# A change to a kernel

A Trainium2 kernel in raw Bass. Each change is traced through the code before it is run; then its result is given, and at the end why.

## The inputs

From the reference program:

~~~python
D_MODEL = 1024
BATCH = 1
SEQ = 256
DEPTH = 2
HEAD_DIM = 64
MIX_HALF = D_MODEL // 2
SGU_GROUPS = 4
SGU_WIDTH = MIX_HALF
SGU_GROUP_DIM = SGU_WIDTH // SGU_GROUPS
CHUNK = 128
DIFF_HEADS = MIX_HALF // (2 * HEAD_DIM)
DIFF_QK = DIFF_HEADS * 2 * HEAD_DIM
DIFF_V = DIFF_HEADS * 2 * HEAD_DIM
Q_BLOCK = 128
DIL_PAIRS = ((128, 1), (512, 4), (2048, 16))
DIL_GROUPS = len(DIL_PAIRS)
DIL_HEADS = MIX_HALF // HEAD_DIM
DIL_WIDTH = DIL_HEADS * HEAD_DIM
WIN_BLOCK = 128
CONV_WIDTH = MIX_HALF
CONV_K = 31
EVEN_IN = 2 * SGU_WIDTH + 2 * DIFF_QK + DIFF_V
ODD_IN = 2 * DIL_GROUPS * DIL_WIDTH + DIL_WIDTH + 2 * CONV_WIDTH
MIX_OUT = SGU_WIDTH + DIFF_V
N_EVEN = (DEPTH + 1) // 2
N_ODD = DEPTH // 2
N_EXPERTS = 16
N_EXPERT_GROUPS = 4
EXPERTS_PER_GROUP = N_EXPERTS // N_EXPERT_GROUPS
TOP_K = 2
EXPERT_FF = D_MODEL // 2
RMS_EPS = 1e-6
LN_EPS = 1e-5
kernel_name = 'hybrid_sgu_diffattn_dilated_conformer_moe'
~~~

The reference program's inputs, by name, type and shape:

~~~text
x: float32 [1, 256, 1024]
c: float32 [1, 1024]
norm1_g: float32 [2, 1024]
norm2_g: float32 [2, 1024]
ada_w: float32 [2, 1024, 6144]
ada_b: float32 [2, 6144]
ev_w_in: float32 [1, 1024, 2560]
ev_w_out: float32 [1, 1024, 1024]
sgu_ln_g: float32 [1, 512]
sgu_ln_b: float32 [1, 512]
sgu_w: float32 [1, 4, 128, 128]
sgu_b: float32 [1, 4, 128]
lam_q1: float32 [1, 64]
lam_k1: float32 [1, 64]
lam_q2: float32 [1, 64]
lam_k2: float32 [1, 64]
diff_subln_g: float32 [1, 128]
od_w_in: float32 [1, 1024, 4608]
od_w_out: float32 [1, 1024, 1024]
conv_w: float32 [1, 31, 512]
conv_b: float32 [1, 512]
conv_ln_g: float32 [1, 512]
conv_ln_b: float32 [1, 512]
router_w: float32 [1024, 16]
router_b: float32 [16]
moe_w_gu: float32 [2, 16, 1024, 1024]
moe_w_down: float32 [2, 16, 512, 1024]
final_g: float32 [1024]
~~~

## The kernel

This version passes the check below. Parts that the changes do not touch are left out, as marked.

~~~python
from contextlib import ExitStack
import concourse.bass as bass
from concourse import mybir
ALU = mybir.AluOpType
ACT = mybir.ActivationFunctionType
AX = mybir.AxisListType.X
F32 = mybir.dt.float32
F32R = mybir.dt.float32r
I32 = mybir.dt.int32
P = 128
D = 1024
KC = D // P
T = 2
PANELS = 7
POS = 16
SLOTS = 64
W = 512
# ... lines 18 to 21 left out
C_C, C_NG, C_ADAB, C_CONVB, C_CLG, C_CLB = 0, 8, 40, 136, 140, 144
C_CONVW = 148
C_SGUB = C_CONVW + 4 * TAPS
C_RW = C_SGUB + 4
C_ALL = C_RW + KC * 16
# ... lines 27 to 32 left out
DENSE = 10
# ... lines 34 to 104 left out
        self.slot = at % PANELS
        self.before = at // PANELS
        self.landed = 16 * (self.before + 1)
        self.done = self.before + 1
def pre_place(l, item):
    return Place(PRE_AT[l] + PRE[l].index(item))
# ... lines 111 to 114 left out
def body_place(l, item):
    return Place(BODY_AT[l] + BODY[l].index(item))
# ... lines 117 to 123 left out
NORM_ROOT = [1, 6, 7, 9, 10]
ATT_PE = ["S0 F T0 S2 T1 A0 A1 F T2 S4 T3 A2 A3 F T4 F T5 F A4 A5".split(),
# ... lines 126 to 132 stand in the diff
        h0 = 4 * j if t == 0 else 2 * (j - 2)
        return t, slice(h0, h0 + nh), nh, nk
# ... lines 135 to 138 left out
def trunk(nc, x, cols, rows, router_b, ada_w, ev_w_in, ev_w_out, sgu_w, od_w_in, od_w_out, w_gu, w_down,
          final_g, out):
    ctx = ExitStack()
    with ctx:
        def sb(name, shape, dt=F32):
            return ctx.enter_context(nc.sbuf_tensor(name, shape, dt))
        def sem(name):
            return ctx.enter_context(nc.semaphore(name))
        ring = sb("ring", [P, PANELS, KC * W])
        xs = sb("xs", [P, T, D])
        xh = sb("xh", [P, T, D])
        with nc.sbuf_tensor("hT_r", [P, KC * T * P], F32R) as hT_r:
            pass
        hT = sb("hT", [P, KC, T * P])
        gb = sb("gb", [P, 2, D])
        col = sb("col", [P, C_ALL])
        ident = sb("ident", [P, P])
        ones = sb("ones", [P, P])
# ... lines 157 to 161 left out
        HEAD, TAIL = 7168, 5632
# ... lines 163 to 165 left out
        mod = sb("mod", [P, 2, 48])
        modp = sb("modp", [P, 2, 16])
        table = sb("table", [P, 344])
        order = sb("order", [P, 16], I32)
        rb_row = sb("rb_row", [P, 16])
        with nc.sbuf_tensor("tail", [P, TAIL], F32) as tail:
            pass
        bank = [ctx.enter_context(nc.psum_tensor(f"bank{b}", [P, 512], F32)) for b in range(8)]
# ... lines 174 to 176 left out
        def view(off, *dims, base=scr):
            n = 1
            for d in dims:
                n *= d
            if base is scr and off >= HEAD:
                base, off = tail, off - HEAD
            v = base[:, off:off + n]
            if len(dims) == 2:
                v = v.rearrange("p (a b) -> p a b", a=dims[0])
            if len(dims) == 3:
                v = v.rearrange("p (a b c) -> p a b c", a=dims[0], b=dims[1])
            if len(dims) == 4:
                v = v.rearrange("p (a b c d) -> p a b c d", a=dims[0], b=dims[1], c=dims[2])
            return v
        sm = lambda off, *dims: view(off, *dims, base=small)
        cact = sm(0, 8)
        ssq, rms_t, rstd = sm(8, 2), sm(10, 2), sm(12, 2)
        shift = lambda l, s, c: mod[:, l, 24 * s + c:24 * s + c + 1]
        scale = lambda l, s, c: mod[:, l, 24 * s + 8 + c:24 * s + 9 + c]
        xshift = lambda l, c: modp[:, l, c:c + 1]
        xscale = lambda l, c: modp[:, l, 8 + c:9 + c]
        def fours(a):
            return a.rearrange("p (q c) -> p c q", c=4)
        def chunks4(a):
            return a.rearrange("p (c q) -> p c q", c=4)
# ... lines 202 to 219 left out
        lg = sm(424, 2, 16)
# ... lines 221 to 232 left out
        one2 = [sm(720 + 2 * k, 2) for k in range(6)]
# ... lines 234 to 247 left out
        qz = [view(0, 4, 256), view(3072, 4, 256)]
        wT, sgw = view(1024, 4, 128), view(3072, 4, 128)
# ... lines 250 to 256 stand in the diff
        glu = view(5120, 4, 286)
        conv = view(7168, 4, 256)
# ... lines 259 to 266 left out
        hT_all = hT[:, :, :].rearrange("p c n -> p (c n)")
        x_hi, x_lo = sb("x_hi", [P, T, D], F32R), sb("x_lo", [P, T, D], F32R)
# ... lines 269 to 286 left out
        room = view(181, 16, base=table)
        rover = view(197, 2, 16, base=table)
# ... lines 289 to 294 stand in the diff
        fgrow = gb[:, 0, :]
        front_done, half_in = sem("front_done"), sem("half_in")
        front_in = [sem("front_in0"), sem("front_in1")]
        panel_in = [sem(f"panel_in{s}") for s in range(PANELS)]
        panel_done = [sem(f"panel_done{s}") for s in range(PANELS)]
# ... lines 300 to 305 left out
        modp_full, modp_out = sem("modp_full"), sem("modp_out")
        acc_out, row_sum, rows_added = (sem(n) for n in ("acc_out", "row_sum", "rows_added"))
        late_out = sem("late_out")
        router_part, router_out, pick_step = (sem(n) for n in ("router_part", "router_out", "pick_step"))
        quarter, xh_dve = sem("quarter"), sem("xh_dve")
        part_ready, acc_ready, half_ready = (sem(n) for n in ("part_ready", "acc_ready", "half_ready"))
        ada_step = sem("ada_step")
        dve_step = sem("dve_step")
# ... lines 314 to 319 stand in the diff
        fill_dve = [sem("fill_dve0"), sem("fill_dve1")]
# ... lines 321 to 328 left out
        class_full, class_out, v_turned, merged, og_turned, out_half = (sem(n) for n in (
# ... lines 330 to 339 left out
        hi_ready, lo_ready = sem("hi_ready"), sem("lo_ready")
# ... lines 341 to 368 left out
        def emptied(l, f):
            mine = FILLS[l][f][1] in DVE_EMPTIES[l]
            n = sum((FILLS[l][g][1] in DVE_EMPTIES[l]) == mine for g in range(f + 1))
            return (fill_dve if mine else fill_act)[l], n
        def wait_fill(eng, l, f):
            pl = pre_place(l, FILLS[l][f][:2])
# ... lines 375 to 380 stand in the diff
            def load(pl, dst, src, wait):
                if wait:
                    sp.wait_ge(panel_done[pl.slot], pl.before)
                sp.dma_start(dst, src).then_inc(panel_in[pl.slot], 16)
# ... lines 385 to 404 left out
            def load_body(l):
                e = {k: k for k in range(NATURAL)}
                for at, (kind, k) in enumerate(BODY[l]):
                    if at == FRONT_AT[l]:
                        sp.wait_ge(turn_free, FRONT_FREE[l])
                        load_front(l, 0, 0)
                    if l == 1 and at == MERGED_AT:
                        sp.wait_ge(merged, 1)
                        for r in range(4):
                            for t in range(T):
# ... lines 415 to 422 stand in the diff
                        load_front(l, 1, e[NATURAL])
                    pl = body_place(l, (kind, k))
# ... lines 425 to 427 left out
                    if k not in e:
                        if k == NATURAL:
                            sp.wait_ge(order_ready, l + 1)
# ... lines 431 to 466 left out
        def _(pool):
# ... lines 468 to 479 left out
            for v in range(8):
                pool.memset(nslope[:, 0, v:v + 1], -(2.0 ** (-2 * (v // 2 + 1))))
                last = pool.memset(nslope[:, 1, v:v + 1], -(2.0 ** -(v + 1)))
# ... lines 483 to 490 left out
            pool.iota(idx, [[-1, 2 * P]], base=P + 256, channel_multiplier=1).then_inc(dist_i, 1)
# ... lines 492 to 497 left out
            pool.affine_select(out=dist[:, 1, :], in_=dist[:, 0, :], compare_op=ALU.is_ge, fill=BIG, base=0,
                               pattern=[[1, 2 * P]], channel_multiplier=-1).then_inc(dist_i, 1)
# ... lines 500 to 505 stand in the diff
                pool.tensor_tensor(to, of, minus_half.to_broadcast([P, of.shape[1]]), ALU.pow).then_inc(pow_done, 1)
            root(0)
# ... lines 508 to 517 left out
            pool.tensor_tensor(router_pick, ident[:, 0:16], ident[:, 32:48], ALU.add).then_inc(pick_step, 1)
            pool.wait_ge(pick_step, 1)
# ... lines 520 to 527 stand in the diff
        @block.tensor
        def _(pe):
            turn, misc = Turn(), Turn()
            def take(which):
                sems = turn_free if which is turn else misc_free
                if which.n:
                    pe.wait_ge(sems, which.value())
            def give(which, ins):
                ins.then_inc(turn_full if which is turn else misc_full, 1)
                which.tick()
            def transposes(blocks, which=None, rows_=P):
                which = which or turn
                b = bank[6] if which is turn else bank[7]
                take(which)
                for k, src in enumerate(blocks):
# ... lines 543 to 577 stand in the diff
                for _ in range(n):
                    pe.matmul(b[:, :], ident[:, :], ident[:, :].unsqueeze(1).to_broadcast([P, 4, P]),
                              start=True, stop=True)
            def ada_sum(acc, pl):
                take(misc)
                pe.wait_ge(panel_done[pl.slot], pl.done)
                ins = column_sums(bank[7], 0, acc, ones[:, 0:1])
                give(misc, ins)
            def column_sums(b, at, acc, one):
                for m in range(4):
                    for g in range(0, P, 32):
# ... lines 589 to 614 stand in the diff
                ins.then_inc(row_sum, 1)
# ... lines 616 to 639 left out
            def fill(l, f, cs=None):
# ... lines 641 to 645 left out
                cs = cs or range(4 * (f % 2), 4 * (f % 2) + 4)
                if f >= 4 and cs[0] == 0:
                    pe.wait_ge(*emptied(l, f - 4))
                    pe.wait_ge(*emptied(l, f - 3))
                x_part, w = (mixT if kind == "out" else hT), panel(pl.slot)
                if f % 2 == 0:
                    pe.wait_ge(panel_in[pl.slot], pl.landed)
                for c in cs:
                    if p == 0 and l == 0 and c < 4:
                        pe.wait_ge(hT_dve, c + 1)
# ... lines 656 to 665 stand in the diff
                                            start=(c == 0), stop=(c == KC - 1), skip_group_check=True)
# ... lines 667 to 671 left out
                if cs[-1] == KC - 1:
                    ins.then_inc(panel_done[pl.slot], 1)
            def attention(l, g, between):
                base = DENSE * l
# ... lines 676 to 770 left out
            def conv_part(j, *cs):
                pl, f = pre_place(1, ("out", j)), 18 + 2 * j
                w = panel(pl.slot)
                if cs[0] == 4:
# ... lines 775 to 778 left out
                    pe.wait_ge(panel_in[pl.slot], pl.landed)
# ... lines 780 to 783 left out
            def attended_T(t):
                pe.wait_ge(cout_ready, t + 1)
# ... lines 786 to 800 stand in the diff
                def late_rows(*js):
# ... lines 802 to 824 left out
                def out_part(j, t, *cs):
                    pl = pre_place(0, ("out", j))
                    pe.wait_ge(panel_in[pl.slot], pl.landed)
                    made = aout_ready if cs[0] < 4 else bout_ready
                    pe.wait_ge(turn_free, mixed[t, made])
                    if cs[0] == 4:
                        pe.wait_ge(*emptied(0, 6 + 2 * j + t))
                        if j == 0:
                            pe.wait_ge(late_out, t + 1)
                    for c in cs:
                        ins = pe.matmul(fill_bank(10 + 2 * j + t, 0)[:, :], mixT[:, c, t * P:(t + 1) * P],
                                        panel(pl.slot)[:, c, :], start=(c == 4), stop=(c == 3), skip_group_check=True)
                    if c == 3:
                        ins.then_inc(*((panel_done[pl.slot], 1) if t else (out_half, 1)))
# ... lines 839 to 867 left out
                out_part(0, 1, 4, 5, 6, 7)
# ... lines 869 to 876 stand in the diff
# ... lines 877 to 929 left out
                pe.wait_ge(*emptied(1, 17))
# ... lines 931 to 964 stand in the diff
                pe.matmul(bank[7][:, 16:32], tri[:, :], oh1[:, 1, :], start=False, stop=True)
                pe.matmul(bank[7][:, 32:48], ones[:, :], oh1[:, 0, :], start=True, stop=False)
# ... lines 967 to 974 stand in the diff
            def gather(b, ccs, slots, w):
                for c, cc in enumerate(ccs):
# ... lines 977 to 982 left out
            def gate_up(b, h, ws, first, last):
                r, done = SLOTS // len(ws), []
# ... lines 985 to 1021 left out
            def experts(l):
# ... lines 1023 to 1068 left out
                def result(b):
# ... lines 1070 to 1078 left out
                    done = down(to, actT[b % 2], ws, ccs)
# ... lines 1080 to 1098 left out
                def residual_in(k):
# ... lines 1100 to 1107 stand in the diff
                        over = pe.value_load(flag[0:1, l:l + 1])
# ... lines 1109 to 1161 left out
            for n in (0, 1):
                ada_row(n)
                keep_busy(1)
# ... lines 1165 to 1177 stand in the diff
        @block.scalar
        def _(act):
            turn = Turn()
            def turn_copy(dst, n):
                act.wait_ge(turn_full, turn.value(1))
                turn.tick()
                act.activation(dst, n, ACT.Copy).then_inc(turn_free, 1)
            def square(ph, k):
                t, j = (k % 2, k // 2) if ph % 2 else (k // 2, k % 2)
                to = view(2048 + W * k, W) if ph % 2 else xh[:, t, j * W:(j + 1) * W]
                of = xs[:, t, j * W:(j + 1) * W] if ph in (0, 1, 3) else bank[4 + k][:, :]
                return act.activation(to, of, ACT.Square, accum_out=ssq4[:, t, j:j + 1])
# ... lines 1190 to 1229 stand in the diff
                t, hs, nh, nk = att_fill(l, j)
# ... lines 1231 to 1236 left out
            def attention(l, g, between):
                base = DENSE * l
# ... lines 1239 to 1335 left out
            def odd():
# ... lines 1337 to 1356 left out
                for c in range(4):
                    act.activation(mixT[:, 4 + c, :], conv[:, c, :], ACT.Silu, scale=col[:, C_CLG + c:C_CLG + c + 1],
                                   bias=col[:, C_CLB + c:C_CLB + c + 1]).then_inc(dout_ready, 1)
# ... lines 1360 to 1364 left out
            def row_out(n):
                l, a = ROUTE_ROWS[n]
                pl = body_place(l, ("A", a))
# ... lines 1368 to 1380 stand in the diff
                    act.wait_ge(*((h_full, h_at(l, "H", g, n)) if k == 2 else (t_full, t_at(l, "H", g, n))))
                    w = width(g)
                    for c, cc in enumerate(chunks(g, n)):
                        ins = act.activation(hg_of[g][:, cc, 0:w], bank[k][:, c * w:(c + 1) * w], ACT.Identity,
                                             scale=xscale(l, cc), bias=xshift(l, cc))
                    ins.then_inc(y_free if k == 2 else t_free, 1)
                def turn_out(kind, n, dst, w):
                    act.wait_ge(t_full, t_at(l, kind, n))
                    act.activation(dst.rearrange("p a b -> p (a b)")[:, 0:w], bank[3][:, 0:w], ACT.Copy).then_inc(t_free, 1)
# ... lines 1390 to 1427 left out
            act.dma_start(xs[:, :, :], x.rearrange("(t p) d -> p t d", p=P)).then_inc(x_in, 16)
            act.wait_ge(cols_in, 16)
            act.wait_ge(consts, 4)
            act.activation(cact, col[:, C_C:C_C + 8], ACT.Silu).then_inc(cact_ready, 1)
            squares(0)
            for l in range(2):
                norm(2 * l)
# ... lines 1435 to 1444 stand in the diff
                overflow(l)
            act.wait_ge(pow_done, NORM_ROOT[4])
            act.wait_ge(fg_half, 1)
            act.activation(xh[:, 0, 0:W], xh[:, 0, 0:W], ACT.Copy, scale=rstd[:, 0:1]).then_inc(final_half, 1)
            act.wait_ge(final_half, 1)
            for t in range(T):
                act.wait_ge(final_ready, t + 1)
                act.dma_start(out[t * P:(t + 1) * P, :], xh[:, t, :]).then_inc(out_sem, 16)
            act.wait_ge(out_sem, 32)
        @block.vector
        def _(dve):
            misc = Turn()
            steps = [0]
            def step(ins):
                steps[0] += 1
                ins.then_inc(dve_step, 1)
                dve.wait_ge(dve_step, steps[0])
            def misc_in():
                dve.wait_ge(misc_full, misc.value(1))
                misc.tick()
# ... lines 1465 to 1503 left out
            def open_phase(ph):
                scale_up(ph // 2, ph % 2, range(8)).then_inc(x_ready, 1)
# ... lines 1506 to 1529 left out
            def rstd_of(ph):
                dve.wait_ge(ssq_ready, ph + 1)
                step(dve.tensor_tensor(ssq, ssq4[:, :, 0], ssq4[:, :, 1], ALU.add))
                dve.tensor_scalar(rms_t, ssq, 1.0 / D, RMS_EPS, ALU.mult, ALU.add).then_inc(pow_asked, 1)
            def tile_1(ph):
                dve.wait_ge(pow_done, NORM_ROOT[ph])
                for j in range(2):
# ... lines 1537 to 1565 stand in the diff
                if n >= 2 and (l == 0 or n >= 8):
# ... lines 1567 to 1674 left out
            def residual(l, f, k):
                j, t = k // 2, k % 2
                if t == 0:
                    dve.wait_ge(out_half, 2 * l + j + 1)
# ... lines 1679 to 1690 stand in the diff
                    o = R_LAM + 128 * k
                    step(dve.tensor_tensor(lam_p[:, k, :], row[:, o:o + 64], row[:, o + 64:o + 128], ALU.mult))
                dve.tensor_reduce(lam_t[:, 0:2], lam_p, AX, ALU.add).then_inc(lam_part, 1)
# ... lines 1694 to 1747 left out
                gates_out(0, (1,))
# ... lines 1749 to 1755 stand in the diff
                ada_acc(acc_odd[0], pre_place(1, ("ada", 4)))
                ada_acc(acc_odd[1], pre_place(1, ("ada", 5)))
# ... lines 1758 to 1838 left out
                dense_scores(5)
# ... lines 1840 to 1847 stand in the diff
                    ins = dve.scalar_tensor_tensor(out=tmp[:, t, :], in0=vals[:, t, :], scalar=one[:, t:t + 1],
                                                   in1=rev16[:, 0:width], op0=ALU.is_ge, op1=ALU.mult)
# ... lines 1850 to 1859 stand in the diff
                step(dve.reciprocal(one2[0], one2[0]))
# ... lines 1861 to 1865 left out
                dve.tensor_tensor(pair_sum, q4[:, :, :, 0], q4[:, :, :, 1], ALU.add).then_inc(misc_free, 1)
# ... lines 1867 to 1888 left out
# ... lines 1889 to 1906 stand in the diff
                step(dve.tensor_tensor(rg[:, 2:4, :], gates, one2[3].unsqueeze(2).to_broadcast([P, 2, 16]), ALU.mult))
                dve.tensor_copy(rg[:, 5, :], bank[7][:, 32:48]).then_inc(misc_free, 1)
                dve.wait_ge(misc_free, misc.n)
                dve.tensor_copy(rg[:, 4, :], no16)
# ... lines 1911 to 1916 stand in the diff
                step(dve.tensor_tensor(chosen, fuller.unsqueeze(1).to_broadcast([P, SORTED, SORTED]),
# ... lines 1918 to 1962 left out
                def activation(b):
                    dve.wait_ge(sil_ready, nth(l, b))
                    dve.tensor_tensor(act_t[b % 2], bank[b % 2][:, 256:512], sil[b % 2], ALU.mult).then_inc(act_ready, 1)
# ... lines 1966 to 2072 left out
            scale_up(0, 0, range(4, 8)).then_inc(x_ready, 1)
            dve.wait_ge(turn_full, 1)
# ... lines 2075 to 2082 stand in the diff
            over = experts(0)
            dve.wait_ge(tail_free, 3)
            overflow(0, over)
            tail_rstd(2)
# ... lines 2087 to 2094 stand in the diff
            overflow(1, over)
            tail_rstd(4)
            dve.wait_ge(fg_in, 16)
            dve.tensor_tensor(xh[:, 0, 0:W], bank[4][:, :], fgrow[:, 0:W], ALU.mult).then_inc(fg_half, 1)
            dve.wait_ge(pow_done, NORM_ROOT[4])
# ... lines 2100 to 2135 left out
~~~

## The check

Each version is built for the chip and then run in the instruction-level simulator with its race detector on. The run must end, and the outputs must be finite and agree with the reference within bounds. A version can fail by a data race, a semaphore race, a deadlock, NaN or inf, wrong values, a read of memory that it has not written, or a refusal by the build. The simulator fills memory that was never written with NaN and refuses most reads of bytes that still belong to an earlier tile.

## Change 1, to the kernel above

~~~diff
--- before.py
+++ after.py
@@ -126,7 +126,7 @@
           "S0 F T0 S2 F T1 A0 A1 F T2 S4 T3 A2 A3 F T4 F T5 A4 A5 F".split()]
 ATT_ACT = ["S0 S1 F T0 T1 S2 S3 F T2 T3 S4 S5 F T4 F T5 F".split(),
            "S0 S1 F T0 T1 S2 S3 T2 T3 F S4 S5 F T4 T5".split()]
-QUARTERS = [[0, 1, 2, 3], [0, 2, 1, 3]]
+QUARTERS = range(4)
 def att_fill(l, j):
     nh, nk, t = (4, P, 0) if j < 2 else (2, 2 * P, 1)
     if l == 0:
@@ -250,7 +250,7 @@
         acc_even = [gb[:, 1, 0:W], gb[:, 1, W:2 * W]]
         acc_odd = [gb[:, 0, 0:W], gb[:, 0, W:2 * W]]
         acc_experts = acc_odd + [gb[:, 1, W:2 * W], view(512, W)]
-        ROW_BANK = [bank[b] for b in (4, 5, 7, 4, 4, 5)]
+        ROW_BANK = [bank[b] for b in (4, 5, 4, 5, 4, 5)]
         def acc_of(j):
             return (acc_even if j // 2 % 2 == 0 else acc_odd)[j % 2]
         sg = gb[:, 1, :].rearrange("p (c n) -> p c n", c=4)
@@ -289,6 +289,9 @@
         target = view(229, SORTED, base=table)
         router_pick = view(272, 16, base=table)
         router_sum = view(0, 2 * P)
+        router_w, router_shift = view(0, P, base=table), view(P, 16, base=table)
+        router_row = view(P + 16, 16, base=table)
+        shifted = sm(762, 8, 16)
         key, fuller = view(243, SORTED, base=table), view(257, SORTED, base=table)
         below, chosen = view(1536, SORTED, SORTED, base=hT_all), view(1732, SORTED, SORTED, base=hT_all)
         picked = view(0, 5, SORTED, SORTED, base=hT_all)
@@ -314,6 +317,8 @@
         x_ready, ssq_ready, pow_done, xh_ready, xT_ready = (sem(n) for n in (
             "x_ready", "ssq_ready", "pow_done", "xh_ready", "xT_ready"))
         hT_dve, hT_act = sem("hT_dve"), sem("hT_act")
+        x_turned, turned_act, turned_dve = sem("x_turned"), sem("turned_act"), sem("turned_dve")
+        router_made, lo_pool, normed = sem("router_made"), sem("lo_pool"), sem("normed")
         turn_full, turn_free = sem("turn_full"), sem("turn_free")
         misc_full, misc_free = sem("misc_full"), sem("misc_free")
         fill_act = [sem("fill_act0"), sem("fill_act1")]
@@ -375,6 +380,10 @@
             eng.wait_ge(panel_done[pl.slot], pl.done)
         def fill_bank(f, l=1):
             return bank[f % 4] if l else bank[4 + f] if f < 2 else bank[(f - 2) % 4]
+        def quarter_bank(l, k):
+            return fill_bank((18 if l else 10) + k, l)
+        def router_bank(l, t):
+            return quarter_bank(l, 1) if t else bank[6]
         block = ctx.enter_context(nc.Block())
         @block.sync
         def _(sp):
@@ -415,8 +424,10 @@
                                 o = 64 * (r % 2) + 32 * t
                                 sp.dma_start(og_token[r::4, t, :], og_class[o:o + 32, r // 2, :]).then_inc(og_turned, 16)
                     if (kind, k) == ("X", NATURAL):
-                        sp.wait_ge(lo_ready, 4 * (l + 1))
-                        sp.wait_ge(row_sum, 4 + 2 * l)
+                        last = pre_place(l, ("out", 1))
+                        sp.wait_ge(panel_done[last.slot], last.done)
+                        sp.wait_ge(ssq_ready, 2 * l + 2)
+                        sp.wait_ge(row_sum, 2 + 4 * l)
                         load_front(l, 1, 1)
                     if (kind, k) == ("D", NATURAL):
                         sp.wait_ge(front_done, 3 * l + 2)
@@ -500,6 +511,16 @@
             roots = [(rstd, rms_t), (mv[:, 2:3], mv[:, 3:4]), (mv[:, 2:3], mv[:, 3:4]),
                      (ms4[:, 4:8], ms4[:, 0:4]), (ms4[:, 4:8], ms4[:, 0:4]), (rstd, rms_t), (rstd, rms_t),
                      (mv[:, 2:4], mv[:, 0:2]), (rstd, rms_t), (rstd, rms_t)]
+            def low_parts(l):
+                pool.wait_ge(router_part, 2 * l + 2)
+                pool.wait_ge(pow_done, NORM_ROOT[2 * l + 1])
+                for h in range(2):
+                    o = slice(h * W, (h + 1) * W)
+                    pool.tensor_scalar(hT_all[:, o], xs[:, 0, o], rstd[:, 0:1], None, ALU.mult).then_inc(normed, 1)
+                    pool.wait_ge(normed, 2 * l + h + 1)
+                    pool.wait_ge(hi_ready, 4 * l + 2 * h + 1)
+                    pool.tensor_tensor(chunks4(x_lo[:, 0, o]), fours(hT_all[:, o]), chunks4(x_hi[:, 0, o].bitcast(F32)),
+                                       ALU.subtract).then_inc(lo_pool, 1)
             def root(n):
                 to, of = roots[n]
                 pool.wait_ge(pow_asked, n + 1)
@@ -520,8 +541,11 @@
             pool.tensor_tensor(router_pick, router_pick, ident[:, 64:80], ALU.add).then_inc(pick_step, 1)
             pool.wait_ge(pick_step, 2)
             pool.tensor_tensor(router_pick, router_pick, ident[:, 112:128], ALU.add).then_inc(pick_step, 1)
-            for n in range(5, 9):
+            root(5)
+            low_parts(0)
+            for n in range(6, 9):
                 root(n)
+            low_parts(1)
             pool.wait_ge(front_done, 6)
             pool.dma_start(fgrow, final_g.partition_broadcast(P)).then_inc(fg_in, 16)
             root(9)
@@ -543,35 +567,46 @@
                     ins = pe.transpose(b[:, k * P:(k + 1) * P], src, ident[:, :])
                 give(which, ins)
             def norm_T(ph):
-                if ph == 1:
-                    next_row(0)
-                    next_row(1)
-                if ph == 3:
-                    next_row(4)
-                    next_row(5)
-                    keep_busy(2, bank[6])
                 for b in range(4):
                     if b % 2 == 0:
-                        pe.wait_ge(xh_ready, 2 * ph + b // 2 + 1)
-                        pe.wait_ge(xh_dve, 2 * ph + b // 2 + 1)
+                        pe.wait_ge(xh_ready, ph + b // 2 + 1)
+                        pe.wait_ge(xh_dve, ph + b // 2 + 1)
                     for k in range(4):
                         c, t = 2 * b + k // 2, k % 2
                         ins = pe.transpose(bank[b][:, k * P:(k + 1) * P], xh[:, t, c * P:(c + 1) * P], ident[:, :])
                     ins.then_inc(xT_ready, 1)
-                if ph == 3:
-                    keep_busy(1, bank[6])
-                if ph == 1:
-                    next_row(2)
-                if ph % 2 == 1:
-                    pe.wait_ge(hT_dve, 4 * (ph + 1))
-                    pe.wait_ge(hT_act, 4 * (ph + 1))
+            def turn_quarter(l, k):
+                j, t = k // 2, k % 2
+                pe.wait_ge(quarter, 4 * l + k + 1)
+                for i in range(4):
+                    c = 4 * j + i
+                    b = quarter_bank(l, 0 if k == 3 and i >= 2 else k)
+                    ins = pe.transpose(b[:, i * P:(i + 1) * P], xs[:, t, c * P:(c + 1) * P], ident[:, :])
+                ins.then_inc(x_turned, 1)
+            def route_quarter(l, k):
+                j, t = k // 2, k % 2
+                if k == 0:
+                    pe.wait_ge(router_made, 2 * l + 1)
+                    pe.wait_ge(turn_free, turn.n)
+                pe.wait_ge(turned_act, 4 * l + k + 1)
+                if k == 3:
+                    pe.wait_ge(turned_dve, l + 1)
+                for i in range(4):
+                    c, o = 4 * j + i, 16 * (4 * j + i - (i == 3))
+                    ins = pe.matmul(router_bank(l, t)[32 * i:32 * i + 32, t * P:(t + 1) * P], router_w[:, o:o + 32],
+                                    hT[:, c, t * P:(t + 1) * P], start=(j == 0), stop=(j == 1), skip_group_check=True)
+                if j:
+                    ins.then_inc(router_part, 1)
+            def shift_row(l):
+                take(misc)
+                pe.wait_ge(router_made, 2 * l + 2)
+                give(misc, pe.matmul(bank[7][:, 0:16], ones[:, :], router_shift, start=True, stop=True))
             def mod_by_fours(ph):
                 l = ph // 2
                 pe.wait_ge(x_ready, ph + 1)
-                pe.wait_ge(acc_out, 2 + 4 * l)
                 for a in range(4):
                     for c in range(4):
-                        ins = pe.matmul(bank[5][32 * a:32 * a + 32, 256 + c:272:4], ident[:, c::4],
+                        ins = pe.matmul(quarter_bank(l, 1)[32 * a:32 * a + 32, c:16:4], ident[:, c::4],
                                         mod[:, l, 24 + a:40:4], start=True, stop=True, skip_group_check=True)
                 ins.then_inc(modp_full, 1)
             def keep_busy(n, b=bank[5]):
@@ -589,26 +624,26 @@
                         ins = pe.matmul(b[g:g + 32, at + m:at + m + 1], acc[:, m * P + g:m * P + g + 32], one,
                                         start=True, stop=True, skip_group_check=True)
                 return ins
-            def row_products(b, pl):
-                pe.wait_ge(panel_in[pl.slot], pl.landed)
-                for c in range(KC):
+            def row_products(b, pl, cs=range(KC)):
+                if cs[0] == 0:
+                    pe.wait_ge(panel_in[pl.slot], pl.landed)
+                for c in cs:
                     g = 32 * (c % 4)
                     ins = pe.matmul(b[g:g + 32, :], cact[:, c:c + 1].to_broadcast([P, 32]), panel(pl.slot)[:, c, :],
                                     start=(c < 4), stop=(c >= 4), skip_group_check=True)
-                ins.then_inc(panel_done[pl.slot], 1)
+                if cs[-1] == KC - 1:
+                    ins.then_inc(panel_done[pl.slot], 1)
             def ada_row(n):
                 if n:
                     pe.wait_ge(acc_ready, n)
                 if n == 3:
                     keep_busy(1, bank[6])
                 row_products(bank[6], pre_place(0, ("ada", FIRST_ADA[n])))
-            def next_row(n):
-                if n == 2:
-                    pe.wait_ge(misc_free, misc.n)
-                if n >= 3:
-                    pe.wait_ge(acc_out, 1 if n == 3 else 4)
+            def next_row(n, cs=range(KC)):
+                if n in (2, 3):
+                    pe.wait_ge(acc_out, n - 1)
                 l, a = ROUTE_ROWS[n]
-                row_products(ROW_BANK[n], body_place(l, ("A", a)))
+                row_products(ROW_BANK[n], body_place(l, ("A", a)), cs)
             def next_row_sum(n):
                 pe.wait_ge(acc_out, n + 1)
                 ins = column_sums(bank[6], 4 * (n % 4), acc_experts[n % 4], thirty_second)
@@ -656,10 +691,10 @@
                     if p == 0 and l == 0 and c >= 4:
                         pe.wait_ge(hT_act, c - 3)
                     if p == 0 and l == 1 and c == 0:
-                        pe.wait_ge(hT_dve, 10)
-                        pe.wait_ge(hT_act, 10)
+                        pe.wait_ge(hT_dve, 6)
+                        pe.wait_ge(hT_act, 6)
                     if p == 0 and l == 1 and c >= 4:
-                        pe.wait_ge(hT_act if c // 2 % 2 else hT_dve, 8 + 2 * (c // 4) + c % 2 + 1)
+                        pe.wait_ge(hT_act if c // 2 % 2 else hT_dve, 4 + 2 * (c // 4) + c % 2 + 1)
                     for h in range(2):
                         if tokens:
                             ins = pe.matmul(banks[h][:, :], x_part[:, c, h * P:(h + 1) * P], w[:, c, :],
@@ -786,15 +821,16 @@
                 transposes([qT[1].rearrange("p a b -> p (a b)")[:, t * 512 + c * P:t * 512 + (c + 1) * P]
                             for c in range(4)])
                 at_turn["out"] = at_turn.get("out", turn.n)
-            def out_rows(j, t):
+            def out_rows(j, t, cs=range(4)):
                 pl = pre_place(1, ("out", j))
                 w = panel(pl.slot)
-                if t == 0 and j == 0:
-                    pe.wait_ge(turn_free, at_turn["out"])
-                for c in range(4):
+                if j == 0 and cs[0] == 0:
+                    pe.wait_ge(turn_free, turn.n if t else at_turn["out"])
+                for c in cs:
                     ins = pe.matmul(fill_bank(18 + 2 * j + t)[:, :], mixT[:, c, t * P:(t + 1) * P], w[:, c, :],
                                     start=False, stop=(c == 3), skip_group_check=True)
-                ins.then_inc(*((panel_done[pl.slot], 1) if t else (out_half, 1)))
+                if cs[-1] == 3:
+                    ins.then_inc(*((panel_done[pl.slot], 1) if t else (out_half, 1)))
             def even():
                 base = 0
                 ada = lambda j: ada_sum(acc_of(j), pre_place(0, ("ada", j)))
@@ -869,8 +905,12 @@
                 gate_rows(0, 0, (1,))
                 out_part(0, 1, 0, 1, 2, 3)
                 gate_row2(0)
-                for t in range(T):
-                    out_part(1, t, 4, 5, 6, 7, 0, 1, 2, 3)
+                turn_quarter(0, 0)
+                out_part(1, 0, 4, 5, 6, 7, 0, 1, 2, 3)
+                turn_quarter(0, 1)
+                route_quarter(0, 0)
+                shift_row(0)
+                out_part(1, 1, 4, 5, 6, 7, 0, 1, 2, 3)
             def odd():
                 for f in range(10):
                     fill(1, f)
@@ -931,34 +971,42 @@
                 pe.wait_ge(class_out, 2)
                 attention(1, 0, [[F(0, 4, 5)], [F(0, 6)], [F(0, 7)], [F(1, 4), lambda: attended_T(0), F(1, 5)],
                                  [F(1, 6)], [F(1, 7)]])
-                out_rows(0, 0)
+                out_rows(0, 0, (0, 1))
                 attended_T(1)
+                out_rows(0, 0, (2, 3))
+                out_rows(0, 1)
+                turn_quarter(1, 0)
                 out_rows(1, 0)
-                pe.wait_ge(turn_free, turn.n)
-                for j in range(2):
-                    out_rows(j, 1)
+                turn_quarter(1, 1)
+                route_quarter(1, 0)
+                shift_row(1)
+                out_rows(1, 1)
             def route(l):
-                for c in range(KC):
-                    g, o = 32 * (c % 4), C_RW + 16 * (c - (c % 4 == 3))
-                    ins = pe.matmul(bank[6][g:g + 32, 0:2 * P], col[:, o:o + 32], hT[:, c, :], start=(c < 4), stop=(c >= 4),
-                                    skip_group_check=True)
-                ins.then_inc(router_part, 1)
+                first = 4 * l
+                turn_quarter(l, 2)
+                route_quarter(l, 1)
+                next_row(first, range(4))
+                turn_quarter(l, 3)
+                route_quarter(l, 2)
+                route_quarter(l, 3)
                 take(misc)
                 pe.wait_ge(pick_step, 3)
-                keep_busy(1, bank[0])
-                pe.wait_ge(acc_out, 3)
-                pe.wait_ge(router_out, l + 1)
                 for t in range(T):
+                    pe.wait_ge(router_out, 2 * l + t + 1)
                     ins = pe.matmul(bank[7][:, t * 16:(t + 1) * 16], router_sum[:, t * P:(t + 1) * P], router_pick,
                                     start=True, stop=True)
                 give(misc, ins)
+                next_row(first, range(4, KC))
+                next_row(first + 1)
                 mod_by_fours(2 * l + 1)
                 if l == 0:
-                    next_row(3)
-                for n in range(4 * l, 3 + 3 * l):
-                    next_row_sum(n)
-                    keep_busy(l, bank[0])
-                keep_busy(2, bank[0])
+                    next_row(2)
+                    next_row_sum(0)
+                    next_row_sum(1)
+                else:
+                    next_row_sum(4)
+                    next_row_sum(5)
+                    keep_busy(3, bank[0])
                 pe.wait_ge(oh_ready, l + 1)
                 pe.matmul(bank[7][:, 0:16], tri[:, :], oh1[:, 0, :], start=True, stop=True)
                 pe.matmul(bank[7][:, 16:32], ones[:, :], oh1[:, 0, :], start=True, stop=False)
@@ -967,8 +1015,7 @@
                 ins = pe.matmul(bank[7][:, 32:48], ones[:, :], oh1[:, 1, :], start=False, stop=True)
                 give(misc, ins)
                 if l == 0:
-                    keep_busy(1, bank[0])
-                    next_row_sum(3)
+                    next_row(3)
                 else:
                     pe.wait_ge(rows_added, 2)
                     gate_row2(1)
@@ -1100,8 +1147,12 @@
                     pe.matmul(bank[4 + k][:, :], ident[:, :], xs[:, k // 2, (k % 2) * W:(k % 2) * W + W],
                               start=False, stop=False, skip_group_check=True)
                 for g, n, k in FIRST_ROWS:
-                    pe.wait_ge(lo_ready, 4 * l + 2 * n + 2)
+                    pe.wait_ge(lo_ready, 2 * l + n + 1)
+                    pe.wait_ge(lo_pool, 2 * l + n + 1)
                     rows(g, n, k)
+                if l == 0:
+                    next_row_sum(2)
+                    next_row_sum(3)
                 for b in range(BLOCKS):
                     if b == BLOCKS - 3:
                         pe.wait_ge(flag_ready, l + 1)
@@ -1165,13 +1216,11 @@
                 ada_row_sum(n)
             keep_busy(1)
             even()
-            norm_T(1)
             route(0)
             over = experts(0)
             overflow(0, over)
             norm_T(2)
             odd()
-            norm_T(3)
             route(1)
             over = experts(1)
             overflow(1, over)
@@ -1190,40 +1239,44 @@
             def squares(ph):
                 if ph == 0:
                     act.wait_ge(x_in, 16)
-                for n, k in enumerate(QUARTERS[ph // 2] if ph % 2 else range(4)):
-                    if ph % 2:
-                        act.wait_ge(quarter, 4 * (ph // 2) + n + 1)
+                for k in QUARTERS:
                     ins = square(ph, k)
                 ins.then_inc(ssq_ready, 1)
+            def quarters(l):
+                for k in QUARTERS:
+                    j, t = k // 2, k % 2
+                    act.wait_ge(quarter, 4 * l + k + 1)
+                    ins = square(2 * l + 1, k)
+                    if k == 3:
+                        ins.then_inc(ssq_ready, 1)
+                    n = 4 if k < 3 else 2
+                    act.wait_ge(x_turned, 4 * l + k + 1)
+                    act.activation(hT[:, 4 * j:4 * j + n, t * P:(t + 1) * P],
+                                   quarter_bank(l, k)[:, 0:n * P].rearrange("p (c n) -> p c n", c=n), ACT.Copy)\
+                       .then_inc(turned_act, 1)
             def tail_squares(l):
                 for k in (0, 1, 3):
                     act.wait_ge(tail_full, 4 * l + k + 1)
                     square(2 * l + 2, k).then_inc(*((ssq_ready, 1) if k == 3 else (tail_free, 1)))
             def high_part(t, h):
-                act.activation(chunks4(x_hi[:, t, h * W:(h + 1) * W]), fours(xh[:, t, h * W:(h + 1) * W]), ACT.Copy)\
-                   .then_inc(hi_ready, 1)
-            def norm(ph):
+                act.activation(chunks4(x_hi[:, t, h * W:(h + 1) * W]), fours(xs[:, t, h * W:(h + 1) * W]), ACT.Copy,
+                               scale=rstd[:, t:t + 1]).then_inc(hi_ready, 1)
+            def rows_0(ph):
                 act.wait_ge(pow_done, NORM_ROOT[ph])
                 for j in range(2):
                     of = bank[4 + j][:, :] if ph == 2 else xs[:, 0, j * W:(j + 1) * W]
                     act.activation(xh[:, 0, j * W:(j + 1) * W], of, ACT.Copy, scale=rstd[:, 0:1]).then_inc(xh_ready, 1)
-                l, s = ph // 2, ph % 2
+            def norm(ph):
+                rows_0(ph)
+                l = ph // 2
                 act.wait_ge(x_ready, ph + 1)
                 for c in ((2, 3, 6, 7) if ph else range(4, 8)):
-                    act.wait_ge(xT_ready, 4 * ph + c // 2 + 1)
+                    act.wait_ge(xT_ready, 2 * ph + c // 2 + 1)
                     act.activation(hT[:, c, :], bank[c // 2][:, 256 * (c % 2):256 * (c % 2) + 256], ACT.Identity,
-                                   scale=scale(l, s, c), bias=shift(l, s, c)).then_inc(hT_act, 1)
+                                   scale=scale(l, 0, c), bias=shift(l, 0, c)).then_inc(hT_act, 1)
                 if ph == 2:
                     for j in range(2):
                         act.activation(xs[:, 0, j * W:(j + 1) * W], bank[4 + j][:, :], ACT.Copy).then_inc(xs_back, 1)
-                if s == 1:
-                    act.wait_ge(xh_ready, 2 * ph + 2)
-                    high_part(0, 0)
-                    if l == 0:
-                        row_out(2)
-                    act.wait_ge(router_part, l + 1)
-                    act.activation(router_sum, bank[6][:, 0:2 * P], ACT.Copy).then_inc(router_out, 1)
-                    high_part(0, 1)
             def mixed_T(c0, t):
                 turn_copy(mixT[:, c0:c0 + 4, t * P:(t + 1) * P], bank[6][:, :].rearrange("p (c n) -> p c n", c=4))
             def exps(l, n, j, s_, nm, den):
@@ -1368,13 +1421,22 @@
                 act.wait_ge(panel_done[pl.slot], pl.done)
                 act.activation(acc_experts[n % 4], ROW_BANK[n][:, :], ACT.Copy).then_inc(acc_out, 1)
             def route(l):
+                for t in range(T):
+                    act.wait_ge(router_part, 2 * l + t + 1)
+                    act.activation(router_sum[:, t * P:(t + 1) * P], router_bank(l, t)[:, t * P:(t + 1) * P], ACT.Copy)\
+                       .then_inc(router_out, 1)
+                act.wait_ge(pow_done, NORM_ROOT[2 * l + 1])
+                high_part(0, 0)
                 act.wait_ge(lgm_ready, l + 1)
                 act.activation(pr, lg, ACT.Exp).then_inc(pr_ready, 1)
+                high_part(1, 0)
+                row_out(4 * l)
+                high_part(0, 1)
+                row_out(4 * l + 1)
+                high_part(1, 1)
                 if l == 0:
+                    row_out(2)
                     row_out(3)
-                act.wait_ge(xh_dve, 4 * l + 4)
-                for h in range(2):
-                    high_part(1, h)
                 act.wait_ge(modp_out, l + 1)
             def experts(l):
                 def rows_in_place(g, n, k):
@@ -1435,10 +1497,7 @@
                 if l == 0:
                     turn_copy(wT, bank[6][:, :].rearrange("p (c n) -> p c n", c=4))
                 even() if l == 0 else odd()
-                squares(2 * l + 1)
-                row_out(4 * l)
-                row_out(4 * l + 1)
-                norm(2 * l + 1)
+                quarters(l)
                 route(l)
                 experts(l)
                 tail_squares(l)
@@ -1537,29 +1596,40 @@
                     of = bank[6 + j][:, :] if ph == 2 else xs[:, 1, j * W:(j + 1) * W]
                     dve.tensor_scalar(xh[:, 1, j * W:(j + 1) * W], of, rstd[:, 1:2], None, ALU.mult).then_inc(xh_dve, 1)
             def hT_rows(ph):
-                l, s = ph // 2, ph % 2
+                l = ph // 2
                 for c in ((0, 1, 4, 5) if ph else range(4)):
-                    dve.wait_ge(xT_ready, 4 * ph + c // 2 + 1)
+                    dve.wait_ge(xT_ready, 2 * ph + c // 2 + 1)
                     dve.tensor_scalar(hT[:, c, :], bank[c // 2][:, 256 * (c % 2):256 * (c % 2) + 256],
-                                      scale(l, s, c), shift(l, s, c),
+                                      scale(l, 0, c), shift(l, 0, c),
                                       ALU.mult, ALU.add).then_inc(hT_dve, 1)
-            def low_part(l, t, h):
-                dve.wait_ge(hi_ready, 4 * l + 2 * t + h + 1)
+            def router_weights(l):
+                open_phase(2 * l + 1)
+                dve.wait_ge(x_ready, 2 * l + 2)
+                w = col[:, C_RW:C_RW + P].rearrange("p (c e) -> p c e", c=KC)
+                sc_, sh_ = (mod[:, l, o:o + 8].unsqueeze(2).to_broadcast([P, KC, 16]) for o in (32, 24))
+                dve.tensor_tensor(router_w.rearrange("p (c e) -> p c e", c=KC), w, sc_, ALU.mult).then_inc(router_made, 1)
+                step(dve.tensor_tensor(shifted, w, sh_, ALU.mult))
+                dve.tensor_reduce(router_shift, shifted.rearrange("p c e -> p e c"), AX, ALU.add).then_inc(router_made, 1)
+            def shift_row_out():
+                misc_in()
+                dve.tensor_copy(router_row, bank[7][:, 0:16]).then_inc(misc_free, 1)
+            def last_quarter_turned(l):
+                dve.wait_ge(x_turned, 4 * l + 4)
+                dve.tensor_copy(hT[:, 6:8, P:2 * P], quarter_bank(l, 0)[:, 2 * P:4 * P].rearrange("p (c n) -> p c n", c=2))\
+                   .then_inc(turned_dve, 1)
+            def low_part(l, h):
+                dve.wait_ge(hi_ready, 4 * l + 2 * h + 2)
                 o = slice(h * W, (h + 1) * W)
-                dve.tensor_tensor(chunks4(x_lo[:, t, o]), fours(xh[:, t, o]), chunks4(x_hi[:, t, o].bitcast(F32)),
-                                  ALU.subtract).then_inc(lo_ready, 1)
+                dve.scalar_tensor_tensor(out=chunks4(x_lo[:, 1, o]), in0=fours(xs[:, 1, o]), scalar=rstd[:, 1:2],
+                                         in1=chunks4(x_hi[:, 1, o].bitcast(F32)), op0=ALU.mult, op1=ALU.subtract)\
+                   .then_inc(lo_ready, 1)
             def norm(ph):
-                l, s = ph // 2, ph % 2
-                if s:
-                    rstd_of(ph)
                 tile_1(ph)
                 dve.wait_ge(x_ready, ph + 1)
                 hT_rows(ph)
                 if ph == 2:
                     for j in range(2):
                         dve.tensor_copy(xs[:, 1, j * W:(j + 1) * W], bank[6 + j][:, :]).then_inc(xs_back, 1)
-                if s == 1:
-                    low_part(l, 0, 0)
             def scores(l, n, j, s_, nm, d):
                 t, hs, nh, nk = att_fill(l, j)
                 dve.wait_ge(score_done, n + 1 if l else n + 2 - n % 2)
@@ -1679,12 +1749,12 @@
                 else:
                     wait_fill(dve, l, f + k)
                 tmp = view((9728 if l else 8192) + 512 * (k % 2), 512)
-                sem_, n = emptied(l, f + QUARTERS[l].index(k))
+                sem_, n = emptied(l, f + k)
                 dve.tensor_tensor(tmp, fill_bank(f + k, l)[:, :], gb[:, 0, j * W:(j + 1) * W], ALU.mult).then_inc(sem_, 1)
                 dve.wait_ge(sem_, n)
                 xx = xs[:, t, j * W:(j + 1) * W]
                 dve.tensor_tensor(xx, xx, tmp, ALU.add).then_inc(quarter, 1)
-                dve.wait_ge(quarter, 4 * l + QUARTERS[l].index(k) + 1)
+                dve.wait_ge(quarter, 4 * l + k + 1)
             def even():
                 dve.wait_ge(rows_in, 16)
                 for k in range(2):
@@ -1749,7 +1819,9 @@
                 residual(0, 10, 0)
                 residual(0, 10, 1)
                 gate_row2_out(0)
+                router_weights(0)
                 residual(0, 10, 2)
+                shift_row_out()
                 residual(0, 10, 3)
             def odd():
                 step(dve.memset(glu[:, :, 0:TAPS - 1], 0.0))
@@ -1840,8 +1912,12 @@
                 token_weights(1)
                 token_out(1)
                 dve.wait_ge(xs_back, 4)
-                for k in QUARTERS[1]:
-                    residual(1, 18, k)
+                residual(1, 18, 0)
+                router_weights(1)
+                residual(1, 18, 1)
+                residual(1, 18, 2)
+                shift_row_out()
+                residual(1, 18, 3)
             def first_place(vals, width, one, tmp):
                 step(dve.tensor_reduce(one, vals, AX, ALU.max))
                 for t in range(T):
@@ -1850,10 +1926,16 @@
                 step(ins)
                 step(dve.tensor_reduce(one, tmp, AX, ALU.max))
             def route(l):
+                last_quarter_turned(l)
+                rstd_of(2 * l + 1)
                 misc_in()
-                logits = bank[7][:, 0:32].rearrange("p (t e) -> p t e", t=2)
-                step(dve.tensor_reduce(one2[0], logits, AX, ALU.max))
-                dve.tensor_tensor(lg, logits, one2[0].unsqueeze(2).to_broadcast([P, 2, 16]), ALU.subtract)\
+                dve.wait_ge(pow_done, NORM_ROOT[2 * l + 1])
+                for t in range(T):
+                    ins = dve.scalar_tensor_tensor(out=lg[:, t, :], in0=bank[7][:, t * 16:(t + 1) * 16],
+                                                   scalar=rstd[:, t:t + 1], in1=router_row, op0=ALU.mult, op1=ALU.add)
+                step(ins)
+                step(dve.tensor_reduce(one2[0], lg, AX, ALU.max))
+                dve.tensor_tensor(lg, lg, one2[0].unsqueeze(2).to_broadcast([P, 2, 16]), ALU.subtract)\
                    .then_inc(lgm_ready, 1)
                 dve.wait_ge(pr_ready, l + 1)
                 step(dve.tensor_reduce(one2[0], pr, AX, ALU.add))
@@ -1889,18 +1971,17 @@
                 ins.then_inc(oh_ready, 1)
                 dve.wait_ge(oh_ready, l + 1)
                 dve.wait_ge(modp_full, l + 1)
-                dve.tensor_copy(modp[:, l, :], bank[5][:, 256:272]).then_inc(modp_out, 1)
+                dve.tensor_copy(modp[:, l, :], quarter_bank(l, 1)[:, 0:16]).then_inc(modp_out, 1)
                 if l == 1:
                     dve.wait_ge(row_sum, 6)
                     dve.tensor_tensor(mod[:, 1, 40:48], bank[6][:, 0:8], col[:, C_ADAB + 88:C_ADAB + 96], ALU.add)\
                        .then_inc(rows_added, 1)
-                low_part(l, 1, 0)
+                low_part(l, 0)
                 misc_in()
                 step(dve.scalar_tensor_tensor(out=rg[:, 0:2, :], in0=bank[7][:, 0:32].rearrange("p (t e) -> p t e", t=2),
                                               scalar=1.0, in1=oh1, op0=ALU.add, op1=ALU.mult))
                 slot_map(pcur[0], rg, 0)
-                for t in range(T):
-                    low_part(l, t, 1)
+                low_part(l, 1)
                 step(dve.tensor_tensor(gates, pr, oh1, ALU.mult))
                 step(dve.tensor_reduce(one2[3], gates, AX, ALU.add))
                 step(dve.reciprocal(one2[3], one2[3]))
@@ -1911,6 +1992,7 @@
                 dve.tensor_copy(rgs[:, 0:4, 2:NATURAL], rg[:, 0:4, 2:NATURAL])
                 step(dve.scalar_tensor_tensor(out=key, in0=rg[:, 5, NATURAL:16], scalar=16.0, in1=no16[:, NATURAL:16],
                                               op0=ALU.mult, op1=ALU.add))
+                dve.wait_ge(lo_pool, 2 * l + 2)
                 step(dve.tensor_tensor(below, key.unsqueeze(1).to_broadcast([P, SORTED, SORTED]),
                                        key.unsqueeze(2).to_broadcast([P, SORTED, SORTED]), ALU.is_lt))
                 step(dve.tensor_reduce(fuller, below, AX, ALU.add))
@@ -2075,8 +2157,6 @@
             dve.wait_ge(dist_i, 2)
             distances()
             even()
-            open_phase(1)
-            norm(1)
             dve.wait_ge(rb_in, 16)
             dve.wait_ge(slots_ready, 7)
             route(0)
@@ -2087,8 +2167,6 @@
             open_phase(2)
             norm(2)
             odd()
-            open_phase(3)
-            norm(3)
             route(1)
             over = experts(1)
             dve.wait_ge(tail_free, 6)
~~~

### Trace

1. The diff in order:
   - `QUARTERS` becomes `range(4)`, and `ROW_BANK` becomes 4,5,4,5,4,5.
   - New views: `router_w` at table 0..127, `router_shift` 128..143, `router_row` 144..159, `shifted` at small 762..889.
   - New semaphores: `x_turned`, `turned_act`, `turned_dve`, `router_made`, `lo_pool`, `normed`. New helpers: `quarter_bank`, `router_bank`.
   - SP's wait before `load_front(l, 1, 1)` changes.
   - Pool gains `low_parts`.
   - PE: `norm_T` now serves ph 0 and 2 only. `turn_quarter`, `route_quarter` and `shift_row` are added. `row_products` can be split. `mod_by_fours` moves bank. `out_rows`, `odd` and `route` are reordered, and sums 2 and 3 move into `experts`.
   - ACT: `quarters` is added, `high_part` reads `xs`, and `route` is reordered.
   - DVE: `router_weights`, `shift_row_out`, `last_quarter_turned` and the new `low_part` are added, with new logits and a `lo_pool` wait.

2. Banks. `quarter_bank(0,k)` = `fill_bank(10+k,0)` gives banks 0,1,2,3; `quarter_bank(1,k)` = `fill_bank(18+k)` gives 2,3,0,1. Does a transpose hit a bank that DVE is still reading? `turn_quarter` waits `quarter >= 4l+k+1`, incremented after the multiply emptied that bank. For k=3, i=2,3 go to columns 256..511 of `quarter_bank(l,0)`; ACT's read of that bank was waited for by `route_quarter(l,0)` (`turned_act >= 4l+1`). Closed.

3. Router accumulation. t=0 uses bank 6 columns 0..127 and t=1 uses bank 1 (l=0) or 3 (l=1), columns 128..255. `start=(j == 0)` comes at k=0,1 and the add at k=2,3. Does anything in between clear the bits? The Trainium skill's PSUM page says that a starting matmul clears a whole bank on the quadrants written. Between k=0 and k=2, besides the router's own k=1, PE issues `shift_row` (bank 7), `out_part(1,1)` (bank 3) or `out_rows(1,1)` (bank 1), quarter 2 (bank 2 or 0), `next_row` (bank 4) and quarter 3 (banks 3,0 or 1,2); for t=1, between k=1 and k=3, the last two count. None touches bank 6, nor bank 1 at l=0 or bank 3 at l=1, while that group is open. Each i starts in its own quadrant 32i. The sums stay intact.

4. Weight slices. For i=3, c=3: o = 16·(3−1) = 32, slice 32..63; c=7: o=96, slice 96..127. Expert columns therefore land on partitions 112..127, which `router_pick` selects through `ident[:, 112:128]`. The slice ends at 128, inside `router_w`.

5. The algebra. Logits were (x·rstd·scale+shift)·w. Now `router_w` = w·mod[32:40], `router_shift` sums w·mod[24:32] over c, `ones` sums it over partitions, and `lg` = bank·rstd + `router_row`. `scale(l,1,c)` is column 32+c and `shift` 24+c, matching. `x_ready >= 2l+2` precedes the multiply. Same values.

6. Counts. `xh_ready`, `xh_dve`: two per normal phase, so ph=2 needs 3 and 4 = ph+1, ph+2. `xT_ready`: 2·2+c//2+1 = 5..8. `hT_dve`: l=1, c=0 waits 6 (columns 0,1 done); c=4 waits 4+2+0+1 = 7, c=5 waits 8. `ssq_ready`: 1, 2, 3, 4, 5. `NORM_ROOT` 6 matches `root(5)`, and 9 matches roots 6 to 8. All agree.

7. Deadlock in layer 0. DVE: residuals 0 and 1, `router_weights`, residual 2, `shift_row_out`, residual 3. PE: quarter 0, `out_part(1,0)`, quarter 1, `route_quarter(0,0)`, `shift_row`, `out_part(1,1)`. Residual 2 needs `out_half` 2 from `out_part(1,0)`, which needs nothing new; `shift_row` needs `router_made` 2, issued before residual 2. ACT copies quarter 0 after `x_turned` 1. No cycle. Layer 1: residual 1 follows `router_weights(1)` and needs `out_rows(0,1)`, issued before `turn_quarter(1,0)`. Also closed.

8. Rows. `next_row(2)` waits `acc_out` 1, bank 4 copied; `next_row(3)` waits 2, bank 5 copied. ACT's `row_out(0)` needs the second half of `next_row(0)`, which PE issues after the logits, while ACT first needs `lgm_ready`; those logits precede it. Does SP block A2 or A3 behind `row_sum`? The old wait was 4 at l=0, so all four A panels must load earlier. `next_row(4)` lost its wait for 4, but `next_row_sum(3)` waited `acc_out` 4.

9. Low parts. `hi_ready` order is (0,0),(1,0),(0,1),(1,1). Pool waits 4l+1 and 4l+3; DVE waits 4l+2 and 4l+4. Pool writes `hT_all` 0..1023 after `router_part` 2l+2, so all router reads of `hT` ended, and waits `normed` between its own instructions. DVE's `below` and later `picked` follow `lo_pool` 2l+2. PE's gathers wait both counts, 2l+n+1. Ordered.

10. `mod_by_fours` writes bank 1 or 3 after `router_out` 2l+2, so ACT has read it. DVE copies 16 columns before `low_part(l, 0)`, whose `lo_ready` PE awaits before `rows`. `keep_busy(3, bank[0])` at l=1 hits quarter 2's bank, already read by `turned_act` 7. Closed.

11. SP's weaker wait. `row_sum` drops to 2 at l=0, so `acc_experts[2]` and `[3]` (gb second half, scratch 512..1023) may still be live when `load_front(l,1,1)` runs. Does the front cover them? Its destination is left out. The `fgrow` load into `gb[:, 0, :]` after `front_done` 6 points to the first half of `gb`, whose row users are sums 0,1 and 4,5: exactly 2+4l. `ssq_ready` covers the squares' scratch and the last out panel covers `mixT`. Plausible but not provable.

12. Sums 2 and 3 now follow `FIRST_ROWS`; they write bank 6, and DVE's reader of `row_sum` 4 is left out. A cycle would need DVE to wait there before feeding the first gathers, which no printed line shows. Other unseen points include the owners of table 0..159 and of `small` 762..889, and the size of `small`.

13. Forecast: no printed line yields a fault. The riskiest access is `load_front(l, 1, 1)` under `row_sum >= 2 + 4 * l`, consistent with the `gb[:, 0]` users; next is Pool's write into `hT_all`, closed by `pool.wait_ge(router_part, 2 * l + 2)`. A race or a cycle through left-out lines remains possible.

Verdict before the run: it passes the check (chance of passing: 69 in 100).

### Result

The version passed the check. It also gave the right result on a Trainium2 chip.

## Why change 1 passed

A near version failed with a data race:

~~~text
PsumBankConflict: PSUM bank conflict (core 0): Activation READ(bank3) and the earlier DVE READ(bank3) both use PSUM bank 3, partitions 0-31, and nothing orders them: the earlier instruction is DVE instruction #185 and engine Activation is only synchronized with DVE instructions through #184.
Prior Instruction I-5986 : DVE TensorCopy wait:S[x_turned]>=4 out=[dt.float32@hT_set+1664:[[2048, 128], [256, 2], [1, 128]]] in=[dt.float32@bank3_set+256:[[512, 128], [1, 256]]]  update:S[turned_dve]++1
[cut]
~~~

From that version to this one (the hunks that bear on the fault; 5 others are left out):

~~~diff
--- before.py
+++ after.py
@@ -579,5 +581,6 @@
                 for i in range(4):
                     c = 4 * j + i
-                    ins = pe.transpose(quarter_bank(l, k)[:, i * P:(i + 1) * P], xs[:, t, c * P:(c + 1) * P], ident[:, :])
+                    b = quarter_bank(l, 0 if k == 3 and i >= 2 else k)
+                    ins = pe.transpose(b[:, i * P:(i + 1) * P], xs[:, t, c * P:(c + 1) * P], ident[:, :])
                 ins.then_inc(x_turned, 1)
             def route_quarter(l, k):
@@ -1613,5 +1616,5 @@
             def last_quarter_turned(l):
                 dve.wait_ge(x_turned, 4 * l + 4)
-                dve.tensor_copy(hT[:, 6:8, P:2 * P], quarter_bank(l, 3)[:, 2 * P:4 * P].rearrange("p (c n) -> p c n", c=2))\
+                dve.tensor_copy(hT[:, 6:8, P:2 * P], quarter_bank(l, 0)[:, 2 * P:4 * P].rearrange("p (c n) -> p c n", c=2))\
                    .then_inc(turned_dve, 1)
             def low_part(l, h):
~~~

The easiest place to break is quarter 3, whose turned halves are drained by two engines at once. `quarters` on ACT waits for `x_turned` at 4l+4 and copies columns 0..255 of `quarter_bank(l, 3)`. `last_quarter_turned` on DVE waits for the same value and copies columns 256..511. Neither waits for the other, so they need different banks.

`b = quarter_bank(l, 0 if k == 3 and i >= 2 else k)` puts the DVE half elsewhere, and `last_quarter_turned` reads `quarter_bank(l, 0)`. ACT and DVE then use banks 3 and 0 at l=0, and banks 1 and 2 at l=1. The reused bank is free: before quarter 3, PE has passed `turned_act` 4l+2, so ACT's copy of quarter 0 is done.

The near version kept both halves in `quarter_bank(l, 3)`. Its message names DVE TensorCopy I-5986, waiting `S[x_turned]>=4`, reading bank3+256. The Activation instruction is not named; it is likely the quarter 3 copy. The columns are disjoint, but the checker's rule, by the message, is one bank and partition group with no order. The Trainium skill's PSUM page says the same: reads against reads collide. The near version on a chip: not run.

The trace in hindsight. The forecast was right. Step 2 came closest: it cleared the reused bank of earlier readers, but never set ACT's and DVE's copies of quarter 3 side by side, so the real risk went untested. Step 13 ranked `load_front` as riskiest instead.

Step 7, "which needs nothing new", is false: `out_part(1, 0)` is queued behind the new `turn_quarter(0, 0)`, which waits for `quarter` 1. Residual 0 supplies it, so there is still no cycle.

Steps 8, 11 and 12 rested partly on left-out lines: the load order, the front's destination, the reader of `row_sum` 4, and the owners of the table columns. The pass settles these for the checker, and the right result on the chip agrees.

To carry over. When a change splits one PSUM tile's evacuation between ACT and DVE behind the same semaphore value, check that the two reads fall in different banks or different partition groups (32 partitions each), or that one waits for the other; without such an order, disjoint columns of one bank and partition group do not suffice, even for two reads.
